# A change to a kernel

A Trainium2 kernel in raw Bass. Each change is traced through the code before it is run; then its result is given, and at the end why.

## The inputs

From the reference program:

~~~python
D_MODEL = 1024
BATCH = 1
SEQ = 256
DEPTH = 2
CHUNK = 64
Q_BLOCK = 128
NORM_EPS = 1e-6
RWKV_HEADS = 8
RWKV_HEAD_DIM = 64
RWKV_WIDTH = RWKV_HEADS * RWKV_HEAD_DIM
DECAY_LORA = 64
ICLR_LORA = 64
GATE_LORA = 128
DECAY_SCALE = math.exp(-0.5)
LNX_EPS = 64e-5
MLA_HEADS = 8
Q_LORA = 384
KV_LORA = 256
QK_NOPE = 64
QK_ROPE = 32
V_HEAD = 64
ROPE_THETA = 10000.0
D_FF = 2816
N_EXPERTS = 8
TOP_K = 2
D_FF_EXPERT = 3584
N_DENSE = (DEPTH + 1) // 2
N_MOE = DEPTH // 2
SHIFT_SIZES = (RWKV_WIDTH, RWKV_WIDTH, RWKV_WIDTH, DECAY_LORA, ICLR_LORA, GATE_LORA)
REST_SIZES = (Q_LORA, KV_LORA, QK_ROPE, D_MODEL, D_MODEL)
SHIFT_WIDTH = sum(SHIFT_SIZES)
IN_WIDTH = SHIFT_WIDTH + sum(REST_SIZES)
HEAD_DIM = 64
A_HEADS = 8
IDX_HEADS = 4
IDX_DIM = 64
TOPK_MAX = 256
B_HEADS = 4
B_VDIM = 2 * HEAD_DIM
D_A = A_HEADS * HEAD_DIM
D_B = B_HEADS * B_VDIM
FFN_HIDDEN = -(-8 * D_MODEL // (3 * 256)) * 256
EPS = 1e-6
DENSE_Q_BLOCK = 128
SPARSE_Q_BLOCK = 32
POS_OFFSET_MAX = 4096
def setup_inputs(seed=0):
    out = dict(first_inputs(seed))
    for name, value in second_inputs(seed + 1).items():
        if name != "x":
            out[name + "_2"] = value
    return out
def setup_inputs(seed=0):
    import zlib
    import numpy as np
    out = dict(_drawn_inputs(seed))
    spreads = {}
    factors = {'a0': 3.275,
     'k_k': 4.222,
     'lnx_g': 3.534,
     'lnx_b': 4.752,
     'q_norm': 7.506,
     'kv_norm': 3.501,
     'router_b': 3.096,
     'a_q_norm_2': 8.0,
     'a_k_norm_2': 8.0,
     'idx_k_norm_2': 3.684,
     'b_q_norm_2': 4.416,
     'b_k_norm_2': 4.991,
     'b_subln_2': 3.488}
    for name, (base, spread) in spreads.items():
        noise = np.random.default_rng([zlib.crc32(name.encode()), seed]).standard_normal(out[name].shape)
        drawn = base * np.exp(spread * noise) if base else spread * noise
        out[name] = __import__('jax').numpy.asarray(drawn.astype(out[name].dtype))
    for name, factor in factors.items():
        out[name] = (out[name] * factor).astype(out[name].dtype)
    return out
~~~

## The kernel

This version passes the check below. Parts that the changes do not touch are left out, as marked.

~~~python
import math
from contextlib import ExitStack
import numpy as np
import concourse.bass as bass
import concourse.mybir as mybir
F32 = mybir.dt.float32
I32 = mybir.dt.int32
ALU = mybir.AluOpType
ACT = mybir.ActivationFunctionType
AX = mybir.AxisListType
P = 128
T = 256
TT = T // P
D = 1024
KD = D // P
# ... lines 16 to 22 left out
SHIFT_M = 14
SHIFT_W = SHIFT_M * P
FF = 2816
FF_E = 3584
EXPERTS = 8
FW = 256
SLOTS = 6
NB = 4
# ... lines 31 to 37 left out
STRIP = 32
# ... lines 39 to 47 left out
LATE = NS * STRIP - 3 * STRIP
FE = 512
CHUNKS_E = FF_E // FE
WIDE = 5
WAYS = 512
# ... lines 53 to 103 left out
    def put(name, a, rows=slice(0, P)):
# ... lines 105 to 145 left out
class Turns:
    def __init__(self, n):
        self.n, self.pos, self.done, self.per = n, 0, [0] * n, 0
    def next(self):
        b = self.pos % self.n
        self.pos += 1
        k = self.done[b]
        self.done[b] += 1
        return b, k, self.per
    def start(self, per):
        self.pos = -(-self.pos // self.n) * self.n
        self.before, self.per = list(self.done), per
# ... lines 158 to 160 left out
        self.done = [b + trips * (d - b) for b, d in zip(self.before, self.done)]
def build(nc, A, out):
    ctx = ExitStack()
    with ctx:
        def sb(name, shape, dt=F32):
            return ctx.enter_context(nc.sbuf_tensor(name, shape, dt))
        def sem(name):
            return ctx.enter_context(nc.semaphore(name))
        ring = sb("ring", [P, SLOTS, 2048])
# ... lines 170 to 176 left out
        sh = sb("sh", [P, SHIFT_M, T])
# ... lines 178 to 194 left out
        accum = ctx.enter_context(nc.psum_tensor("accum", [P, KD, T], F32))
        area = [b[:, :] for b in bank] + [accum[:, 2 * i:2 * i + 2, :].rearrange("p j t -> p (j t)") for i in range(4)]
        ring_loaded = [sem(f"ring_loaded{i}") for i in range(SLOTS)]
# ... lines 198 to 200 left out
        dve_step, act_step = sem("dve_step"), sem("act_step")
        silu_ready = sem("silu_ready")
        acc_full = sem("acc_full")
# ... lines 204 to 212 left out
        h_ready = sem("h_ready")
# ... lines 214 to 244 left out
        x_squared, squares_added = sem("x_squared"), sem("squares_added")
        state_ready = sem("state_ready")
        tanh_w = sem("tanh_w")
        up_in = sem("up_in")
        vectors_in, vectors_first = sem("vectors_in"), sem("vectors_first")
        vectors_zeroed = sem("vectors_zeroed")
# ... lines 251 to 256 stand in the diff
            sent[name] = sent.get(name, 0) + 1
            return 1
        def counts_of(who):
# ... lines 260 to 262 left out
            def next_of(name, per=1):
                k = heard[who, name] = heard.get((who, name), 0) + per
                return k
            def read_out(key):
                b, k, per = used_banks[key]
                return drained[b], count(k + 1, per)
            def full(key):
                b, k, per = used_banks[key]
                return filled[b], count(k + 1, per)
            def stepped():
                steps[0] += 1
                return steps[0]
            return reg, count, next_of, read_out, full, stepped
        def psum_of(key):
            return area[used_banks[key][0]]
        def reader_of(key):
            return drained[used_banks[key][0]]
        W4 = w4[:, :]
        def slot4(i, n=1):
            return W4[:, i * 1024:(i + n) * 1024]
        def tiles(i, n):
            return W4[:, i * 1024:i * 1024 + n * T].rearrange("p (j t) -> p j t", t=T)
        def chunk_heads(i):
            return slot4(i)[:, 0:512].rearrange("p (h t) -> p h t", t=64)
        def c(name, lo=0, hi=None):
# ... lines 288 to 317 left out
        Z4, T4, Loff = [chunk_heads(2), chunk_heads(15)], [chunk_heads(3), chunk_heads(14)], [chunk_heads(6), chunk_heads(1)]
# ... lines 319 to 324 left out
        bon = tiles(19, 4)
        yT, ysq = tiles(14, 4), tiles(15, 4)
        sq = h
        MV = sh[:, 0:4, :].rearrange("p (a b) t -> p a (b t)", a=TT)
        U = sh[:, 4:8, :].rearrange("p (a b) t -> p a (b t)", a=TT)
        sqk, rsk, sqa, rsy = tiles(16, 4), tiles(17, 4), tiles(0, 5), tiles(18, 4)
        rs = tiles(2, 8)
        mrg1 = tiles(12, 8)
        qraw, qsin, qrot, krot = tiles(0, 8), tiles(2, 8), tiles(4, 8), tiles(6, 8)
        mvn = slot4(8).rearrange("p (a n) -> p a n", a=TT)
        sm1, pb1, pT1 = (slot4(i)[:, 0:768].rearrange("p (b n) -> p b n", b=2) for i in (9, 10, 1))
        oT1 = tiles(15, 4)
        tmp1 = tiles(16, 4)
# ... lines 338 to 343 stand in the diff
        wide = [ring[:, 2 * i:2 * i + 2, :].rearrange("p a n -> p (a n)") for i in range(3)] + \
            [W4[:, wide_at + 4096 * i:wide_at + 4096 * (i + 1)] for i in range(2)]
        h_nat = sg[:, 0:8, :].rearrange("p (a k) t -> p a (k t)", a=TT)
        pick_in = sh[:, 0:6, :].rearrange("p j t -> p (j t)").rearrange("p (a s) -> p a s", a=TT)
        pick_out = sh[:, 6:12, :]
# ... lines 349 to 354 left out
        def hidT(j, lo, hi):
            return h[:, 2 * j:2 * j + 2, :].rearrange("p m t -> p (m t)")[:, lo:hi] if j < 4 else \
# ... lines 357 to 380 left out
        keys, ranks, ids, key_of, left, most, more, need = (words(8) for _ in range(8))
        upto, before, base, nth_at, nth_rank = (words(8) for _ in range(5))
# ... lines 383 to 403 left out
        def _(pe):
            reg, count, next_of, read_out, full, stepped = counts_of("pe")
            banks, beside, slots = Turns(NB), ([3], [0] * 4), Turns(SLOTS)
            release, wide_release = [], []
            def mm(o, lhsT, rhs, start=True, stop=True, last=False, skip=False):
                ins = nc.tensor.matmul(o, lhsT, rhs, start=start, stop=stop, skip_group_check=skip)
                if wide_release and not last:
                    ins.then_inc(wide_used[wide_release.pop(0)], 1)
                elif release and not last:
                    ins.then_inc(ring_used[release.pop(0)], 1)
                return ins
# ... lines 415 to 430 left out
            def take_at(key, b):
                if b >= NB:
                    k = beside[1][b - NB]
                    beside[1][b - NB] += 1
                else:
                    k = banks.done[b]
                    banks.done[b] += 1
                used_banks[key] = b, k, 0
                if k:
                    pe.wait_ge(drained[b], k)
                return area[b], filled[b]
            def piece(kc, n=None):
                s, k, per = slots.next()
                n = n or 2048 // kc
                pe.wait_ge(ring_loaded[s], count(k + 1, per) * 16)
                return s, (lambda k0, lo, hi: ring[:, s, k0 * n + lo:k0 * n + hi])
# ... lines 447 to 450 left out
            def sumsq(tag, groups, src=sq, take=take):
                pe.wait_ge(squared, next_of("squared"))
                for g, js in enumerate(groups):
                    t, f = take(tag + (g,))
                    contract(t[:, 0:T], len(js), lambda k: ones[:, :], lambda k: src[:, js[k], :]).then_inc(f, 1)
            def sums(tag, mat, n, src, take=take):
# ... lines 457 to 476 left out
            def attention(tag, q_of, k_of, v_of, rows, take_scores, beside=None, first=None):
# ... lines 478 to 497 left out
                for hd in range(n):
# ... lines 499 to 512 left out
                    mm(t[rows(hd), P:T], v_of(hd, 1), pT[:, hd % 2, T:T + P], False, True, last=True,
                       skip=True).then_inc(f, 1)
# ... lines 515 to 524 left out
            def first_norm_sums(tag):
                place = []
                def pair(p):
                    if p == 0:
                        place.extend(take(tag + (0,)))
                    t, f = place
                    pe.wait_ge(x_squared, next_of("x_squared"))
                    for k in (2 * p, 2 * p + 1):
                        ins = mm(t[:, 0:T], ones[:, :], sq[:, k, :], k == 0, k == KD - 1, last=k == KD - 1)
                    if p == 3:
                        ins.then_inc(f, 1)
# ... lines 536 to 551 left out
            def norm_sums(tag, take=take, single=False):
                def pair(p):
                    if p < 3:
                        return
                    t, f = zeroed_columns(tag + (0,), take)
                    one_ = ones[:, 0:1]
                    if single:
                        pe.wait_ge(squares_added, next_of("squares_added"))
                        column_sums(t, 0, sq, one_)
                        pe.wait_ge(x_squared, next_of("x_squared", 4))
                        column_sums(t, 6, sq, one_)
                        pe.wait_ge(x_squared, next_of("x_squared"))
                    else:
                        pe.wait_ge(squares_added, next_of("squares_added"))
                        column_sums(t, 0, sq, one_)
                        column_sums(t, 1, sq, one_)
                        pe.wait_ge(x_squared, next_of("x_squared", 3))
                        column_sums(t, 4, sq, one_)
                        column_sums(t, 5, sq, one_)
                        pe.wait_ge(x_squared, next_of("x_squared"))
                        column_sums(t, 6, sq, one_)
                        pe.wait_ge(x_squared, next_of("x_squared"))
                    column_sums(t, 7, sq, one_, True).then_inc(f, 1)
                    norm_rows(tag, 2, take)
                    keep_busy(4 if tag[0] in ("n1", "n2") else 2)
                return pair
            def two_norm_sums():
                def pair(p):
                    if p < 3:
                        return
                    (t0, f0), (t1, f1) = zeroed_columns(("nf", 0)), zeroed_columns(("m1", 0, 0))
                    keep_busy(8)
                    pe.wait_ge(squares_added, next_of("squares_added"))
                    for k, squares in ((0, 6), (6, 2), (7, 2)):
                        pe.wait_ge(x_squared, next_of("x_squared", squares))
                        column_sums(t1, k, sq, c("eps", 0, 1))
                        ins = column_sums(t1, k, sqg, ones[:, 0:1], k == 7)
                    ins.then_inc(f1, 1)
                    for k in (0, 6, 7):
                        ins = column_sums(t0, k, sq, ones[:, 0:1], k == 7)
                    ins.then_inc(f0, 1)
                    norm_rows(("m1", 0), 2)
                    norm_rows(("nf",), 6)
                return pair
            def normed_h(k):
                pe.wait_ge(h_ready, next_of("h_ready"))
                return h[:, k, :]
            def project_tile(tag, kt, src, at, held):
# ... lines 600 to 604 left out
                contract(t[:, 0:T], kt, lambda k: w(k, m * P, m * P + P), lambda k: src[:, k, :]).then_inc(f, 1)
                if m == 16 // kt - 1:
                    release.append(s)
            def project(tag, kt, src, pair=None, parts=None):
                def part(at, k):
                    if parts and at == 0:
                        pe.wait_ge(parts, next_of("merged"))
                    return src[:, k, :]
                n = 2048 // kt
                for q in range(D // n):
                    s, w = piece(kt)
                    for m in range(n // P):
                        at = q * (n // P) + m
                        t, f = take(tag + (at,))
                        contract(t[:, 0:T], kt, lambda k: w(k, m * P, m * P + P), lambda k: part(at, k)).then_inc(f, 1)
# ... lines 620 to 624 left out
            def ffn_up(key, first):
                s1, w1 = piece(8)
                s3, w3 = piece(8)
                for m in range(2):
                    t, f = take(key + (m,))
                    for half, w in ((0, w1), (1, w3)):
                        for k in range(KD):
                            moving = normed_h(k) if first and m == half == 0 else h[:, k, :]
                            ins = mm(t[:, half * T:half * T + T], w(k, m * P, m * P + P), moving,
                                     k == 0, k == KD - 1, last=(half == 1 and k == KD - 1))
                    ins.then_inc(f, 1)
                release.extend([s1, s3])
            def ffn_down(key, b, opens=False):
                s2, w2 = piece(2)
# ... lines 639 to 644 left out
            def ffn_last(key, b, pair):
                s2, w2 = piece(2)
                for k in range(2):
                    pe.wait_ge(*read_out(key + (k,)))
                for m in range(KD):
# ... lines 650 to 652 left out
                    if m % 2:
                        ins.then_inc(acc_full, one("acc_full"))
# ... lines 655 to 668 left out
            def folded_columns():
                pe.wait_ge(*read_out(("mods",)))
                t, f = take(("mod_columns",))
                for w in range(2):
                    for m in range(2):
                        ins = mm(t[:, 24 * w + 12 * m:24 * w + 12 * m + 12], mods_rows[:, w * T + m * P:w * T + (m + 1) * P],
                                 c("pick_q"), last=True, skip=True)
                ins.then_inc(f, 1)
            def ffn(key, rows, pair):
                n, mods = FF // FW, key == ("ffn", 0)
                for i in range(n):
                    ffn_up(key + (i,), i == 0)
                    if mods and i == n - 1:
                        fold_mods()
                    if i == 0:
                        pe.wait_ge(*read_out(rows))
                    else:
                        ffn_down(key + (i - 1,), (i - 1) % 2, i == 1)
# ... lines 687 to 692 stand in the diff
                for m in range(4):
                    ins = nc.tensor.transpose(t[:, m * P:(m + 1) * P], hid_e[:, j, m * P:(m + 1) * P], ident)
                ins.then_inc(f, 1)
            def turn_picks(n):
                t, f = take_at(("picks", n), 4 + n % 2)
# ... lines 698 to 707 left out
            def experts(norm):
# ... lines 709 to 750 left out
                def weights(n, s):
                    w = wide[n % WIDE]
                    r, q = STRIPS[s]
                    if r is not None:
                        return w[:, r * WAYS:(r + 1) * WAYS]
                    if q < NJ:
                        return w[:, bass.ds(way[q] * WAYS, WAYS)]
                    return copies[n % 2][:, q - SPARE, :]
                for n, (kind, i, k) in enumerate(PIECES):
                    first, last = (k == 0, k == KD - 1) if kind != "d" else (True, True)
# ... lines 761 to 828 left out
            first = first_norm_sums(("n1", 0))
# ... lines 830 to 841 left out
            for l in range(2):
                rest_at, mods_at, held = [0], [0], [None]
                def rest_tile():
# ... lines 845 to 850 left out
                    lo, M, at = tile
# ... lines 852 to 1092 left out
                pe.wait_ge(x_ready, next_of("x_ready", 5))
            for l in range(2):
# ... lines 1095 to 1119 left out
                def gate_tiles(tag, hd):
                    for m in GATES_AT[tag][hd + 1]:
# ... lines 1122 to 1125 left out
                        lo = m % 2 * P
                        contract(t[:, 0:T], KD, lambda k: w(k, lo, lo + P), lambda k: h[:, k, :]).then_inc(f, 1)
# ... lines 1128 to 1132 left out
                    gate_tiles("A", hd)
# ... lines 1134 to 1186 left out
                          lambda hd, kt: avn[:, kt, hd * 64:hd * 64 + 64], side, take_beside, beside_a)
                pe.wait_ge(ysub, next_of("ysub"))
                project(("ub", l), 4, oB2)
# ... lines 1190 to 1196 stand in the diff
                pe.wait_ge(x_ready, next_of("x_ready", 2))
                for a in range(TT):
                    t, f = take(("out", a, g))
# ... lines 1200 to 1203 left out
        def _(act):
            reg, count, next_of, read_out, full, stepped = counts_of("act")
            def fn(o, i, f, **kw):
                return nc.scalar.activation(o, i, f, **kw)
            def square_pair(p):
                fn(sq[:, 2 * p:2 * p + 2, :], x[:, 2 * p:2 * p + 2, :], ACT.Square).then_inc(x_squared, one("x_squared"))
# ... lines 1210 to 1235 left out
            def table_of_roots():
                fn(ncol[:, 9:10], ones[:, 0:1], ACT.Sqrt)
            def projected_squares(name, l):
# ... lines 1239 to 1243 left out
                for k in (6, 7):
                    act.wait_ge(*read_out((name, l, k)))
                    fn(sq[:, k, :], x[:, k, :], ACT.Square).then_inc(x_squared, one("x_squared"))
            def x_squares():
                table_of_roots()
                for p in range(3):
                    act.wait_ge(x_ready, next_of("x_ready"))
                    square_pair(p)
                for k in (6, 7):
                    act.wait_ge(x_ready, next_of("x_ready"))
                    fn(sq[:, k, :], x[:, k, :], ACT.Square).then_inc(x_squared, one("x_squared"))
            def shift_h(shifts):
                for j in range(KD):
                    act.wait_ge(scaled_h, next_of("scaled_h"))
                    fn(h[:, j, :], h[:, j, :], ACT.Identity, bias=shifts[:, j:j + 1]).then_inc(h_ready, one("h_ready"))
# ... lines 1259 to 1306 left out
            def gated_hidden(key, n):
                begun = 0
                for i in range(n):
                    for m in range(2):
                        act.wait_ge(*full(key + (i, m)))
                        t = psum_of(key + (i, m))
                        fn(sil[:, (2 * i + m) % 4, :], t[:, 0:T], ACT.Silu).then_inc(silu_ready, 1)
                        if key == ("ffn", 0):
                            used = mods_until(i - 1, 1) if m == 0 else mods_until(i, 0)
                            for at in range(begun, min(24, used + 3)):
                                begin_mod(at)
# ... lines 1318 to 1323 stand in the diff
            def mod_copy(l, i):
                act.wait_ge(mod_summed, next_of("mod_summed"))
                fn(mod_rows[l, i], accum[:, mod_at[l, i], :], ACT.Copy).then_inc(mod_copied, one("mod_copied"))
# ... lines 1327 to 1329 left out
            for b, name in enumerate(("positions", "positions_2")):
# ... lines 1331 to 1333 left out
            fn(cpad[:, 0:KD, 11], psum_of(("c",))[:, 0:KD], ACT.Silu).then_inc(reader_of(("c",)), 1)
            act.wait_ge(*read_out(("c",)))
            fn(small[:, 123:124], cpad[:, 0, 11:12], ACT.Copy).then_inc(silu_c, one("silu_c"))
            for l in range(2):
# ... lines 1338 to 1347 left out
                if l == 0:
# ... lines 1349 to 1353 left out
                    fn(small[:, 127:128], rope[:, 3, 0:1], ACT.Copy).then_inc(sines, one("sines"))
# ... lines 1355 to 1380 left out
                for i, m in enumerate([at for _, _, ms in B1_PIECES for _, _, at in ms]):
# ... lines 1382 to 1384 left out
                    if i == 2:
                        act.wait_ge(shifted, next_of("shifted"))
                        fn(sh[0:64, 12, :], sh[0:64, 12, :], ACT.Tanh).then_inc(tanh_w, one("tanh_w"))
                        fn(sh[:, 13, :], sh[:, 13, :], ACT.Sigmoid).then_inc(sig_g, one("sig_g"))
                    elif i == 4:
                        lora()
                    elif i == 6:
# ... lines 1392 to 1394 left out
                        fn(sqk[:, :, :], kk[:, :, :], ACT.Square).then_inc(squared, one("squared"))
# ... lines 1396 to 1404 left out
                def copy_out(key, dst):
                    act.wait_ge(*full(key))
                    fn(dst, psum_of(key)[:, 0:512], ACT.Copy).then_inc(reader_of(key), 1)
# ... lines 1408 to 1465 left out
                for hd in range(8):
                    half = slice(64 * (hd % 2), 64 * (hd % 2) + 64)
# ... lines 1468 to 1528 left out
            for p in range(3):
                act.wait_ge(x_ready, next_of("x_ready"))
                square_pair(p)
                fn(sqg[:, 2 * p:2 * p + 2, :], xg[:, 2 * p:2 * p + 2, :], ACT.Square).then_inc(x_squared, one("x_squared"))
            for k in (6, 7):
                act.wait_ge(x_ready, next_of("x_ready"))
                fn(sq[:, k, :], x[:, k, :], ACT.Square).then_inc(x_squared, one("x_squared"))
                fn(sqg[:, k, :], xg[:, k, :], ACT.Square).then_inc(x_squared, one("x_squared"))
            column_roots(("m1", 0, 0), 0, 2)
            column_roots(("nf", 0), 4)
            for l in range(2):
                if l:
                    column_roots(("m1", l, 0), 0)
                def head_squares(i):
                    g, n = HN_GROUPS[i]
                    fn(sq2[:, 0:n, :], qk[:, g:g + n, :], ACT.Square).then_inc(squared, one("squared"))
# ... lines 1545 to 1600 left out
                for _, n, kind in B2_PIECES:
# ... lines 1602 to 1623 left out
                    else:
                        for m in range(2):
                            act.wait_ge(*full(("tr", l, kind + m)))
                            nc.scalar.activation(qk[:, kind + m, :], psum_of(("tr", l, kind + m))[:, 0:T], ACT.Copy
# ... lines 1628 to 1633 left out
                act.wait_ge(*read_out(("B", l, "o", 2)))
                act.wait_ge(*read_out(("B", l, "o", 3)))
                fn(sq2[:, :, :], oB2[:, :, :], ACT.Square).then_inc(squared, one("squared"))
# ... lines 1637 to 1643 stand in the diff
            for g in range(2):
                for a in range(TT):
                    act.wait_ge(*full(("out", a, g)))
                    nc.scalar.activation(h[:, 2 * (2 * a + g):2 * (2 * a + g) + 2, :].rearrange("p j t -> p (j t)"), psum_of(("out", a, g))[:, 0:512], ACT.Copy
                                         ).then_inc(reader_of(("out", a, g)), 1)
# ... lines 1649 to 1654 left out
        def _(dve):
            reg, count, next_of, read_out, full, stepped = counts_of("dve")
            gates = Turns(1)
            V = nc.vector
            def tt(o, a, b, op):
                return V.tensor_tensor(o, a, b, op)
# ... lines 1661 to 1664 left out
            MUL, ADD, SUB = ALU.mult, ALU.add, ALU.subtract
# ... lines 1666 to 1673 left out
            def rows_of(key):
                rows = key[:-1] + ("rows",)
                dve.wait_ge(*full(rows))
                return psum_of(rows)[:, 0:T]
            def rows_read(key):
                rows = key[:-1] + ("rows",)
                at = 8 if key[0] != "nf" else 10
                V.tensor_copy(ncol[:, at:at + 1], psum_of(rows)[:, 0:1]).then_inc(reader_of(rows), 1)
            def full_norm(key, dst, gains, done, name, first=False):
# ... lines 1683 to 1687 left out
                for j in range(KD):
                    stt(dst[:, j, :], x[:, j, :], gains[:, j:j + 1], by, MUL, MUL).then_inc(done, one(name))
                if not first:
                    rows_read(key)
            def add_squares(p, both=False, more=1, until=2):
                tiles = [sq, sqg] if both else [sq]
                if p == 0 or p > until:
                    return
                dve.wait_ge(x_squared, next_of("x_squared", len(tiles) * (2 if p == 1 else 1)))
# ... lines 1697 to 1708 left out
                    next_of("x_squared", more * len(tiles))
# ... lines 1710 to 1771 left out
            def pick(s, m, k, gt_, eq_, cum_, st):
# ... lines 1773 to 1781 left out
                V.tensor_tensor_scan(cum_, c("reset")[:, 1:2].to_broadcast([P, n]), eq_, 0.0, MUL, ADD).then_inc(dve_step, 1)
# ... lines 1783 to 1789 left out
            def part_of_mod(n):
                b = n % 3
                dve.wait_ge(mod_loaded[b], (n // 3 + 1) * 16)
                for k in range(KD):
                    w, by, to = mod_in[b][:, k * T:(k + 1) * T], cpad[:, k, 11:12], mod_part[:, n, :]
# ... lines 1795 to 1808 left out
            def gated_hidden(key, n):
                parts = 0
                for i in range(n):
                    for m in range(2):
# ... lines 1813 to 1815 left out
                        _, k, per = gates.next()
                        dve.wait_ge(silu_ready, count(k + 1, per))
                        tt(hid[:, i % 2, m, :], t[:, T:2 * T], sil[:, b, :], MUL).then_inc(reader_of(key + (i, m)), 1)
                        if key == ("ffn", 0):
                            for at in range(parts, mods_until(i, m)):
                                part_of_mod(at)
# ... lines 1822 to 1827 stand in the diff
                    t, y = psum_of(("ed", i, k, j)), y_of(j)[:, k % 2 * 512:(k % 2 + 1) * 512]
                    if i or k > 1:
                        dve.wait_ge(*read_out(("ed", i, k - 2, j) if k > 1 else ("ed", i - 1, k + 6, j)))
# ... lines 1831 to 1837 left out
            def twice(ap):
                return ap.unsqueeze(1).to_broadcast([P, TT] + list(ap.shape[1:]))
# ... lines 1840 to 1848 left out
            def on_picks(a, static, dyn, own, op):
                shape = [P, NSTAT // 3, 3, STRIP]
                dst = static_slots(pick_in[:, a, :]).rearrange("p j (c i) -> p j c i", i=STRIP)
                rows = dst if own else c("row").unsqueeze(1).unsqueeze(1).to_broadcast(shape)
                first = tt(dst, rows, static[:, a, :].rearrange("p (j c) -> p j c", c=3).unsqueeze(3).to_broadcast(shape), op
# ... lines 1854 to 1856 left out
                dst = first_slots(pick_in[:, a, :])
                tt(dst, dst if own else over(c("row"), NJ), each(dyn[:, a, 0:NJ], STRIP), op)
                dst = pick_in[:, a, LATE:].rearrange("p (s i) -> p s i", i=STRIP)
                return tt(dst, dst if own else over(c("row"), 3), each(dyn[:, a, NJ:NDYN], STRIP), op)
            def route():
                index = c("index")
                ts(unpicked, picked, -UNSEL, UNSEL + 1.0, MUL, ADD).then_inc(selected, one("selected"))
                dve.wait_ge(selected, sent["selected"])
# ... lines 1865 to 1887 left out
                dve.wait_ge(grouped, sent["grouped"])
# ... lines 1889 to 1933 left out
            dve.wait_ge(cpad_zeroed, sent["cpad_zeroed"])
# ... lines 1935 to 2254 left out
            for l in range(2):
                if l:
                    full_norm(("m1", l, 0), h, col2(l, "attn_norm", 0, 8), h_ready, "h_ready")
                else:
# ... lines 2259 to 2261 left out
                    for j in range(KD):
                        stt(h[:, j, :], xg[:, j, :], col2(0, "attn_norm", j), by, MUL, MUL
                            ).then_inc(h_ready, one("h_ready"))
# ... lines 2265 to 2272 left out
                    for b in range(2):
                        tt(small[:, 8 + b:9 + b], small[:, 5 + 2 * b:6 + 2 * b], small[:, 4 + 2 * b:5 + 2 * b], SUB).then_inc(dve_step, 1)
# ... lines 2275 to 2277 left out
                def selection_scores(lo, hi, a):
                    s = sc[:, lo:hi]
                    ts(s, rl[:, 0, lo:hi], iwt[:, a, 0:1]).then_inc(dve_step, 1)
                    dve.wait_ge(dve_step, stepped())
                    for hd in range(1, 4):
                        stt(s, rl[:, hd, lo:hi], iwt[:, a, hd:hd + 1], s, MUL, ADD).then_inc(dve_step, 1)
                        dve.wait_ge(dve_step, stepped())
                    tt(s, s, c("causal", lo, hi), ADD).then_inc(dve_step, 1)
                    dve.wait_ge(dve_step, stepped())
                    V.tensor_copy(wk[:, lo:hi], s).then_inc(dve_step, 1)
                    dve.wait_ge(dve_step, stepped())
                m8 = small[:, 48:56]
                def selection_rounds(lo, hi, first, last):
                    for r in range(first, last):
                        V.max(m8, wk[:, lo:hi]).then_inc(dve_step, 1)
                        dve.wait_ge(dve_step, stepped())
                        if r < K_SEL // 8 - 1:
                            V.match_replace(wk[:, lo:hi], m8, wk[:, lo:hi], GONE).then_inc(dve_step, 1)
# ... lines 2296 to 2316 left out
                for part, (g, n) in enumerate(HN_GROUPS):
# ... lines 2318 to 2324 left out
                    dve.wait_ge(headscaled, sent["headscaled"])
# ... lines 2326 to 2366 left out
                for m in range(KD):
                    dve.wait_ge(*full(("wo2", l, m)))
                    t = psum_of(("wo2", l, m))
                    tt(x[:, m, :], t[:, 0:T], x[:, m, :], ADD).then_inc(reader_of(("wo2", l, m)), 1)
                    if m in (4, 6):
# ... lines 2372 to 2384 stand in the diff
            reg, count, next_of, read_out, full, stepped = counts_of("sp")
            slots, wide_until = Turns(SLOTS), {}
            def load(src, kc, n):
                s, k, per = slots.next()
                if k or per:
                    sp_.wait_ge(ring_used[s], k + reg[0] * per if per else k)
                if s in wide_until:
                    sp_.wait_ge(wide_used[s // 2], wide_until.pop(s))
                sp_.dma_start(ring[:, s, 0:kc * n].rearrange("p (c n) -> p c n", c=kc), src).then_inc(ring_loaded[s], 16)
            def rows(w):
                return w.rearrange("(c p) n -> p c n", p=P)
            def matrix(w, kt):
                n = 2048 // kt
                for q in range(D // n):
                    load(rows(w)[:, :, q * n:(q + 1) * n], kt, n)
            def modulation(l, i, first=0, last=12):
                for q in range(first, last):
                    load(rows(A["ada_w"][l, i])[:, :, q * 256:(q + 1) * 256], 8, 256)
            def ffn_pieces(n, w1, w3, w2):
                def down(q):
                    load(w2[q * FW:(q + 1) * FW, :].rearrange("(c p) n -> p c n", p=P), 2, D)
                for q in range(n):
                    load(rows(w1)[:, :, q * FW:(q + 1) * FW], 8, FW)
                    load(rows(w3)[:, :, q * FW:(q + 1) * FW], 8, FW)
                    if q:
                        down(q - 1)
# ... lines 2411 to 2416 stand in the diff
                for i, (at, n, _) in enumerate(B1_PIECES):
                    if l == 0 and i == 3:
                        modulation(0, 0, MOD_NOW)
                    load(rows(A["w_in"][l])[:, :, at:at + n], 8, n)
                tile, mods = 0, 0
                for what in FILL_ALL:
                    if what == "R":
                        if tile % 2 == 0:
                            at, n, _ = B1_REST[tile // 2]
                            load(rows(A["w_in"][l])[:, :, at:at + n], 8, n)
# ... lines 2427 to 2438 left out
                else:
                    sp_.wait_ge(ids_ready, next_of("ids_ready"))
                    for n, (kind, i, k) in enumerate(PIECES):
# ... lines 2442 to 2444 left out
                        if n < SLOTS // 2:
                            for half in (2 * n, 2 * n + 1):
                                sp_.wait_ge(ring_used[half], slots.done[half])
# ... lines 2448 to 2451 left out
                        for r in range(EXPERTS):
                            if kind == "d":
                                row = i * FE + k // 2 * P
                                for to, col in ((n - 1) % WIDE, 0), (n % WIDE, WAYS):
                                    src = A["moe_w2"][0, bass.ds(expert[r], 1), row:row + P, col:col + WAYS]
                                    sp_.dma_start(wide[to][:, r * WAYS:(r + 1) * WAYS], src.rearrange("o p n -> p (o n)")
                                                  ).then_inc(wide_loaded[to], 16)
                            else:
                                to = n % WIDE
                                src = A["moe_w1" if kind == "g" else "moe_w3"][0, bass.ds(expert[r], 1), k * P:(k + 1) * P, i * FE:(i + 1) * FE]
                                sp_.dma_start(wide[to][:, r * WAYS:(r + 1) * WAYS], src.rearrange("o p n -> p (o n)")
                                              ).then_inc(wide_loaded[to], 16)
                    for half in range(SLOTS):
                        wide_until[half] = -(-(len(PIECES) - half // 2) // WIDE)
            for l in range(2):
                for at, n, kind in B2_PIECES:
                    load(rows(A["w_in_2"][l])[:, :, at:at + n], 8, n)
                matrix(A["w_up_b_2"][l], 4)
# ... lines 2470 to 2476 stand in the diff
                r = src.shape[0] if len(src.shape) == 2 else 1
                pool.dma_start(vrow[row:row + r, v, col:col + n],
                               src if len(src.shape) == 2 else src.unsqueeze(0)
# ... lines 2480 to 2498 left out
            for l in range(2):
                if l:
                    b, k, _ = used_banks["g", 0, 3]
# ... lines 2502 to 2521 left out
            for l in range(2):
                for part, (g, n) in enumerate(HN_GROUPS):
                    pool.wait_ge(headscaled, len(HN_GROUPS) * l + part + 1)
# ... lines 2525 to 2537 left out
def kernel(**inputs):
# ... lines 2539 to 2543 left out
    arrays, A = {}, {}
    for name in _INS + ["consts"]:
        a = constants() if name == "consts" else _np.ascontiguousarray(inputs[name])
        arrays[f"in_{name}_dram"] = a
        A[name] = nc.dram_tensor(f"in_{name}_dram", a.shape, _mybir.dt.from_np(a.dtype), kind="ExternalInput").ap()
# ... lines 2549 to 2552 left out
~~~

## The check

Each version is built for the chip and then run in the instruction-level simulator with its race detector on. The run must end, and the outputs must be finite and agree with the reference within bounds. A version can fail by a data race, a semaphore race, a deadlock, NaN or inf, wrong values, a read of memory that it has not written, or a refusal by the build. The simulator fills memory that was never written with NaN and refuses most reads of bytes that still belong to an earlier tile. The race detector takes semaphore waits and drains, with what follows from them, as order. Queue order serves between TensorE's matmuls and transposes, except in the row-tile case below; on another engine it does not order a compute instruction's write after an earlier compute instruction's read, whatever the distance. It also counts as data races, when nothing orders them, two engines on one PSUM bank and 32-partition quadrant, reads included; two matmuls from different row tiles of one tiling mode into one bank and quadrant; and two Pool instructions in which different Q7 cores both read or both write the same 16 partitions, the cores being counted from each operand's start partition. A wait on an engine's compute instruction covers its earlier compute instructions. Most reads of SBUF or PSUM bytes last written under another tensor's name are refused, padding included.

## Change 1, to the kernel above

~~~diff
--- before.py
+++ after.py
@@ -251,6 +251,8 @@
         x_in = sem("x_in")
         x_ready = sem("x_ready")
         yg_ready = sem("yg_ready")
+        weight_sums_ready, weight_sums_used = sem("weight_sums_ready"), sem("weight_sums_used")
+        token_sums_ready, first_copied = sem("token_sums_ready"), sem("first_copied")
         ysub = sem("ysub")
         sent, heard, used_banks = {}, {}, {}
         def one(name):
@@ -338,6 +340,31 @@
         kpe = tiles(17, 4)
         hid = tiles(0, 4).rearrange("p (b m) t -> p b m t", b=2)
         sil = tiles(1, 4)
+        FT = FF // P
+        hidden = tiles(0, FT)
+        hidden_sums = W4[:, FT * T:2 * FT * T]
+        h_sums = W4[:, 2 * FT * T:2 * FT * T + 2048].rearrange("p (i k t) -> p i k t", i=4, t=P)
+        sums_at = 2 * FT * T + 2048
+        weight_sums = [W4[:, sums_at + 2048 * b:sums_at + 2048 * (b + 1)] for b in range(2)]
+        parts_at = sums_at + 4096
+        parts = [W4[:, parts_at + 1024 * b:parts_at + 1024 * (b + 1)].rearrange("p (i t) -> p i t", t=P) for b in range(3)]
+        DOWN_PARTS = [(0, 4), (8, 4), (16, 3)]
+        UP_UNITS, DOWN_UNITS = 2 * (FF // FW - 1), D // FW
+        UNIT_PIECES = UP_UNITS + DOWN_UNITS * len(DOWN_PARTS)
+        def hidden_sums_of(j):
+            k0, half = DOWN_PARTS[j]
+            return hidden_sums[:, k0 * T:k0 * T + 4 * half * P].rearrange("p (i k t) -> p i k t", i=4, t=P)
+        def halves_of_tokens(src, half):
+            lo, hi = src[:, 0:half, :], src[:, half:2 * half, :]
+            return lo[:, :, 0:P], lo[:, :, P:T], hi[:, :, 0:P], hi[:, :, P:T]
+        def weight_sums_of(n, half):
+            return weight_sums[n % 2][:, 0:4 * half * P].rearrange("p (i k t) -> p i k t", i=4, t=P)
+        def unit_of_piece(n):
+            if n < UP_UNITS:
+                return n, 0, True
+            unit, part = divmod(n - UP_UNITS, len(DOWN_PARTS))
+            return UP_UNITS + unit, part, part == len(DOWN_PARTS) - 1
+        weights_at = {}
         hgT = W4[:, 0:KD * SLOTS_E].rearrange("p (k s) -> p k s", k=KD)
         y_at = KD * SLOTS_E
         wide_at = y_at + NJ * D
@@ -687,6 +714,53 @@
                 if mods:
                     folded_columns()
                 ffn_last(key + (n - 1,), (n - 1) % 2, pair)
+            def seven_products(key, parts_of, unit):
+                (a, full_a), (b, full_b) = take_at(key + ("a",), 2 * (unit % 4)), (None, None)
+                for part, (n, half, src, sums, ready) in enumerate(parts_of):
+                    first, final = part == 0, part == len(parts_of) - 1
+                    s, w = piece(2 * half, FW)
+                    weights_at[key[0:2] + (n,)] = s, slots.done[s] * 16
+                    for name, count_ in ready:
+                        pe.wait_ge(name, count_)
+                    B11, B12, B21, B22 = halves_of_tokens(src, half)
+                    W = weight_sums_of(n, half)
+                    def product(o, left, right, opens, done=None):
+                        for k in range(half):
+                            ins = mm(o, left(k), right[:, k, :], opens and first and k == 0, final and k == half - 1,
+                                     last=done is not None and k == half - 1, skip=True)
+                        if done is not None:
+                            ins.then_inc(done, 1)
+                    A11, A12, A22 = (lambda k: w(k, 0, P)), (lambda k: w(half + k, 0, P)), (lambda k: w(half + k, P, FW))
+                    S1, S2, S3, S4 = ((lambda k, i=i: W[:, i, k, :]) for i in range(4))
+                    T1, T2, T3, T4 = (sums[:, i] for i in range(4))
+                    product(a[:, 0:P], A11, B11, True)
+                    product(a[:, P:2 * P], A12, B21, False)
+                    pe.wait_ge(weight_sums_ready, next_of("weight_sums_ready"))
+                    product(a[:, 2 * P:3 * P], S2, T2, False)
+                    product(a[:, 3 * P:4 * P], S1, T1, False, full_a if final else None)
+                    if first:
+                        b, full_b = take_at(key + ("b",), 2 * (unit % 4) + 1)
+                    product(b[:, 0:P], S3, T3, True)
+                    one("weight_sums_used")
+                    product(b[:, P:2 * P], S4, B22, False, weight_sums_used)
+                    product(b[:, 2 * P:3 * P], A22, T4, False, full_b if final else None)
+                    release.append(s)
+            def fast_ffn(key, rows, pair):
+                ffn_up(key + (0,), True)
+                pe.wait_ge(*read_out(rows))
+                summed = next_of("token_sums_ready", 1 + len(DOWN_PARTS)) - len(DOWN_PARTS)
+                for n in range(UP_UNITS):
+                    ready = [(token_sums_ready, summed)] if n == 0 else []
+                    seven_products(key + ("unit", n), [(n, KD // 2, h[:, :, :], h_sums, ready)], n)
+                for g in range(DOWN_UNITS):
+                    parts_of = []
+                    for j, (k0, half) in enumerate(DOWN_PARTS):
+                        ready = [(token_sums_ready, summed + j + 1)] if g == 0 else []
+                        parts_of.append((UP_UNITS + g * len(DOWN_PARTS) + j, half, hidden[:, k0:k0 + 2 * half, :],
+                                         hidden_sums_of(j), ready))
+                    seven_products(key + ("unit", UP_UNITS + g), parts_of, UP_UNITS + g)
+                if pair:
+                    pair(3)
             def turn_hidden(i, j):
                 pe.wait_ge(*read_out(("eu", i, j)))
                 t, f = take_at(("eht", i, j), 4 + j % 2)
@@ -1190,7 +1264,7 @@
                 pe.wait_ge(*read_out(("A", l, "o", 7)))
                 project(("ua", l), 4, oA2)
                 project(("wo2", l), 8, mrg2, norm_sums(("m2", l), take_beside, True), merged)
-                ffn(("ffn2", l), ("m2", l, "rows"), norm_sums(("m1", 1)) if l == 0 else None)
+                fast_ffn(("ffn2", l), ("m2", l, "rows"), norm_sums(("m1", 1)) if l == 0 else None)
                 if l == 0:
                     pe.wait_ge(x_ready, next_of("x_ready", 5))
             for g in range(2):
@@ -1318,6 +1392,17 @@
                             begun = max(begun, min(24, used + 3))
             def ffn(key):
                 gated_hidden(key, FF // FW)
+            def fast_ffn(key):
+                for m in range(2):
+                    act.wait_ge(*full(key + (0, m)))
+                    fn(sh[:, m, :], psum_of(key + (0, m))[:, 0:T], ACT.Silu).then_inc(silu_ready, 1)
+                for n in range(UP_UNITS + DOWN_UNITS):
+                    unit, to = key + ("unit", n), parts[n % 3]
+                    act.wait_ge(*full(unit + ("a",)))
+                    fn(to[:, 7, :], psum_of(unit + ("a",))[:, 0:P], ACT.Copy).then_inc(first_copied, one("first_copied"))
+                    if n < UP_UNITS and n % 2 == 0:
+                        act.wait_ge(*read_out(unit + ("b",)))
+                        fn(to[:, 0:4, :], to[:, 0:4, :], ACT.Silu).then_inc(silu_ready, 1)
             def copy_folded():
                 act.wait_ge(*full(("mods",)))
                 fn(mods_rows, psum_of(("mods",)), ACT.Copy).then_inc(reader_of(("mods",)), 1)
@@ -1637,7 +1722,7 @@
                 attention(("A", l), beside_a)
                 projected_squares("wo2", l)
                 column_roots(("m2", l, 0), 0)
-                ffn(("ffn2", l))
+                fast_ffn(("ffn2", l))
                 if l == 0:
                     x_squares()
             next_of("x_ready", 4)
@@ -1822,6 +1907,113 @@
                             parts = mods_until(i, m)
             def ffn(key):
                 gated_hidden(key, FF // FW)
+            def token_sums(dst, src, half):
+                B11, B12, B21, B22 = halves_of_tokens(src, half)
+                tt(dst[:, 0], B12, B11, SUB).then_inc(dve_step, 1)
+                first = stepped()
+                tt(dst[:, 2], B22, B12, SUB)
+                dve.wait_ge(dve_step, first)
+                tt(dst[:, 1], B22, dst[:, 0], SUB).then_inc(dve_step, 1)
+                dve.wait_ge(dve_step, stepped())
+                tt(dst[:, 3], B21, dst[:, 1], SUB).then_inc(token_sums_ready, one("token_sums_ready"))
+            def fast_ffn(key, add_to_x):
+                loaded = {}
+                def weights(n):
+                    _, part, _ = unit_of_piece(n)
+                    half = KD // 2 if n < UP_UNITS else DOWN_PARTS[part][1]
+                    s, until = weights_at[key + (n,)]
+                    w = ring[:, s, 0:2 * half * FW].rearrange("p (k n) -> p k n", n=FW)
+                    A11, A12 = w[:, 0:half, 0:P], w[:, half:2 * half, 0:P]
+                    A21, A22 = w[:, 0:half, P:FW], w[:, half:2 * half, P:FW]
+                    return A11, A12, A21, A22, weight_sums_of(n, half), ring_loaded[s], until
+                def first_sum(n):
+                    A11, A12, A21, A22, S, arrived, until = weights(n)
+                    dve.wait_ge(arrived, until)
+                    if n > 1:
+                        dve.wait_ge(weight_sums_used, next_of("weight_sums_used"))
+                    tt(S[:, 0], A21, A22, ADD).then_inc(dve_step, 1)
+                    loaded[n] = stepped()
+                def middle_sums(n):
+                    A11, A12, A21, A22, S, _, _ = weights(n)
+                    tt(S[:, 2], A11, A21, SUB)
+                    dve.wait_ge(dve_step, loaded[n])
+                    tt(S[:, 1], S[:, 0], A11, SUB).then_inc(dve_step, 1)
+                    loaded[n] = stepped()
+                def last_sum(n):
+                    A11, A12, A21, A22, S, _, _ = weights(n)
+                    dve.wait_ge(dve_step, loaded[n])
+                    tt(S[:, 3], A12, S[:, 1], SUB).then_inc(weight_sums_ready, one("weight_sums_ready"))
+                def from_first_bank(u):
+                    unit, to = key + ("unit", u), parts[u % 3]
+                    bank_a = psum_of(unit + ("a",)).rearrange("p (i t) -> p i t", t=P)
+                    dve.wait_ge(first_copied, next_of("first_copied"))
+                    tt(to[:, 0:6:5, :], to[:, 7:8, :].to_broadcast([P, 2, P]), bank_a[:, 1:3, :], ADD).then_inc(dve_step, 1)
+                    dve.wait_ge(dve_step, stepped())
+                    tt(to[:, 4, :], to[:, 5, :], bank_a[:, 3, :], ADD).then_inc(reader_of(unit + ("a",)), 1)
+                def seventh_product(u):
+                    unit, to = key + ("unit", u), parts[u % 3]
+                    bank_b = psum_of(unit + ("b",))
+                    dve.wait_ge(*read_out(unit + ("a",)))
+                    dve.wait_ge(*full(unit + ("b",)))
+                    tt(to[:, 3:7:3, :], to[:, 4:6, :], bank_b[:, 0:P].unsqueeze(1).to_broadcast([P, 2, P]), ADD).then_inc(dve_step, 1)
+                    loaded["seventh"] = stepped()
+                def other_quarters(u):
+                    unit, to = key + ("unit", u), parts[u % 3]
+                    dve.wait_ge(dve_step, loaded["seventh"])
+                    tt(to[:, 1:3, :], to[:, 4:7:2, :], psum_of(unit + ("b",))[:, P:3 * P].rearrange("p (i t) -> p i t", t=P),
+                       ADD).then_inc(reader_of(unit + ("b",)), 1)
+                def gated(u):
+                    _, k, _ = gates.next()
+                    dve.wait_ge(*read_out(key + ("unit", u, "b")))
+                    dve.wait_ge(silu_ready, k + 1)
+                    q = (u + 1) // 2
+                    ins = tt(hidden[:, 2 * q:2 * q + 2, :].rearrange("p j t -> p (j t)"),
+                             parts[(u - 1) % 3][:, 0:4, :].rearrange("p i t -> p (i t)"),
+                             parts[u % 3][:, 0:4, :].rearrange("p i t -> p (i t)"), MUL)
+                    for j, (k0, half) in enumerate(DOWN_PARTS):
+                        if 2 * q + 2 == k0 + 2 * half:
+                            ins.then_inc(dve_step, 1)
+                            dve.wait_ge(dve_step, stepped())
+                            token_sums(hidden_sums_of(j), hidden[:, k0:k0 + 2 * half, :], half)
+                def finished(u):
+                    if u < UP_UNITS:
+                        if u % 2:
+                            gated(u)
+                    else:
+                        dve.wait_ge(*read_out(key + ("unit", u, "b")))
+                        add_to_x(u - UP_UNITS, parts[u % 3])
+                token_sums(h_sums, h[:, :, :], KD // 2)
+                first_sum(0)
+                middle_sums(0)
+                last_sum(0)
+                for m in range(2):
+                    dve.wait_ge(*full(key + (0, m)))
+                    _, k, _ = gates.next()
+                    dve.wait_ge(silu_ready, k + 1)
+                    tt(hidden[:, m, :], psum_of(key + (0, m))[:, T:2 * T], sh[:, m, :], MUL).then_inc(reader_of(key + (0, m)), 1)
+                before = None
+                for n in range(UNIT_PIECES):
+                    u, _, final = unit_of_piece(n)
+                    more = n + 1 < UNIT_PIECES
+                    if before is not None:
+                        seventh_product(before)
+                    if more:
+                        first_sum(n + 1)
+                    if before is not None:
+                        other_quarters(before)
+                    if more:
+                        middle_sums(n + 1)
+                    if final:
+                        from_first_bank(u)
+                    if more:
+                        last_sum(n + 1)
+                    if before is not None:
+                        finished(before)
+                    before = u if final else None
+                seventh_product(before)
+                other_quarters(before)
+                finished(before)
+                next_of("weight_sums_used", 2)
             def add_y(i, k):
                 for j in range(NJ):
                     dve.wait_ge(*full(("ed", i, k, j)))
@@ -2372,13 +2564,16 @@
                         add_squares(m // 2 - 1, more=2)
                 dve.wait_ge(*read_out(("wo2", l, 7)))
                 full_norm(("m2", l, 0), h, col2(l, "ffn_norm", 0, 8), h_ready, "h_ready")
-                ffn(("ffn2", l))
-                for lo, hi in ((0, 2), (2, 4), (4, 6), (6, 7), (7, 8)) if l == 0 else ((0, 2), (2, 4), (4, 6), (6, 8)):
-                    if lo != 7:
-                        dve.wait_ge(acc_full, next_of("acc_full"))
-                    tt(x[:, lo:hi, :], x[:, lo:hi, :], accum[:, lo:hi, :], ADD).then_inc(x_ready, one("x_ready"))
-                    if l == 0 and hi == 6:
+                dve.wait_ge(h_ready, sent["h_ready"])
+                def add_to_x(g, quarters):
+                    for lo, n in ((0, 1), (1, 1)) if (l, g) == (0, 3) else ((0, 2),):
+                        m = 2 * g + lo
+                        new = quarters[:, 2 * lo:2 * lo + 2 * n, :].rearrange("p i t -> p (i t)")
+                        old = x[:, m:m + n, :].rearrange("p j t -> p (j t)")
+                        tt(old, old, new, ADD).then_inc(x_ready, one("x_ready"))
+                    if (l, g) == (0, 2):
                         add_squares(1, until=1)
+                fast_ffn(("ffn2", l), add_to_x)
                 dve.wait_ge(x_ready, sent["x_ready"])
         @block.sync
         def _(sp_):
@@ -2411,6 +2606,13 @@
                 down(n - 1)
             def ffn(w1, w3, w2):
                 ffn_pieces(FF // FW, w1, w3, w2)
+            def fast_ffn(w1, w3, w2):
+                for q in range(FF // FW):
+                    load(rows(w1)[:, :, q * FW:(q + 1) * FW], KD, FW)
+                    load(rows(w3)[:, :, q * FW:(q + 1) * FW], KD, FW)
+                for g in range(DOWN_UNITS):
+                    for k0, half in DOWN_PARTS:
+                        load(rows(w2)[:, k0:k0 + 2 * half, g * FW:(g + 1) * FW], 2 * half, FW)
             for l in range(2):
                 if l == 0:
                     modulation(0, 0, 0, MOD_NOW)
@@ -2470,7 +2672,7 @@
                 matrix(A["w_up_a_2"][l], 4)
                 matrix(A["w_out_2"][l], 8)
                 w = A["w_ffn_in_2"][l]
-                ffn(w[:, 0:FF], w[:, FF:2 * FF], A["w_ffn_out_2"][l])
+                fast_ffn(w[:, 0:FF], w[:, FF:2 * FF], A["w_ffn_out_2"][l])
         @block.gpsimd
         def _(pool):
             def vector_in(v, row, src, n=P, col=0):
~~~

### Trace

1. The hunks in order.
- Four semaphores are added: `weight_sums_ready`, `weight_sums_used`, `token_sums_ready`, `first_copied`.
- Views over W4 are added: `hidden`, `hidden_sums`, `h_sums`, two `weight_sums`, three `parts`; also `weights_at`.
- PE gains `seven_products` and `fast_ffn`, on areas 0 to 7 through `take_at`; its `ffn` call for "ffn2" is replaced.
- ACT gains `fast_ffn` (silu into `sh`, copy into `parts[..][:,7]`, silu in place), and its call is replaced.
- DVE gains token sums, weight sums, combination and gating; x is updated by `add_to_x` in place of the `acc_full` loop.
- SP gains `fast_ffn` loads, w2 by column groups.

2. Space in W4, in fp32 words. FT = 22, so `hidden` = 5632 and `hidden_sums` ends at 11264. `h_sums` ends at 13312, `weight_sums` at 17408, and `parts` at 17408 + 3072 = 20480. `tiles(19, 4)` covers words 19456 to 20480, so W4 reaches at least 20480. The views fit.

3. Algebra. With w as [k, m], the stationary k-halves give A11 = w(k<half, m lo), A12 = w(k≥half, m lo), A21 = (k<half, m hi), A22. The views in `weights` agree.
S1 = A21+A22, S2 = S1−A11, S3 = A11−A21, S4 = A12−S2. T1 = B12−B11, T2 = B22−T1, T3 = B22−B12, T4 = T2−B21 in Winograd; here index 3 holds B21 − T2, the negative.
Code: `S[:,0]`=S1, `S[:,1]`=S2, `S[:,2]`=S3, `S[:,3]`=S4; likewise `dst[:,0..3]`.
Bank a holds P1=A11B11, P2=A12B21, P6=S2T2, P5=S1T1. Bank b holds P7=S3T3, P3=S4B22, and A22·(B21−T2) = −P4.
C11=P1+P2; C12=P1+P6+P5+P3; C21=P1+P6+P7−P4; C22=P1+P6+P7+P5.

4. Combination. `to[:,7]`=P1. `to[:, 0:6:5]` are slots 0 and 5, with P1 + bank_a[1:3] giving slot 0 = C11 and slot 5 = P1+P6. Then slot 4 = P1+P6+P5. `to[:, 3:7:3]` are slots 3 and 6, = `to[:,4:6]` + P7: slot 3 = C22, slot 6 = P1+P6+P7. `to[:,1:3]` = slots 4 and 6 plus b[1:3]: slot 1 = slot 4 + P3 = C12, and slot 2 = slot 6 − P4 = C21. Slots 0 to 3 are m-low (t low, t high), m-high (t low, t high), which flattens to two tiles of 256. Correct.

5. Accumulation flags. In bank a only the first matmul of product one has `start`: `opens and first and k == 0`. Bank b opens on S3T3. Other products find clear bits and overwrite, which the Trainium skill's PSUM page describes as the sound idiom: `first_mm` only on the first matmul of the bank. Later parts carry start=False everywhere and add. `stop` has no effect on the chip, and `skip=True` accompanies it.

6. PE counts for `release`. `release.append(s)` makes a later mm without `last` signal `ring_used`. A matmul on PE covers earlier ones, so any later mm suffices for PE reads. DVE also reads the ring weights: S4 reads A12, S2 reads A11. Could the slot be released before DVE is finished? PE waits `weight_sums_ready` for piece n before S2T2, and `last_sum` is DVE's last op on that slot. Its increment covers the earlier untagged `tt(S[:,2])`, because a wait on an engine's compute instruction covers its earlier compute instructions. The release comes after that. Closed.

7. Do releases get consumed? `done` products pass last only at k = half−1, so half ≥ 3 leaves free mm. After the final piece of layer 0 the last release waits for the norm sums' matmuls. In `product` with done, the k=half−1 mm is `last`, so no double increment. Product one with `opens` pops at k=0. Closed.

8. `weight_sums_used`. PE increments once per piece on S4B22, after S1, S2 and S3 are read (S4 too). DVE waits it for n>1: first wait at n=2 asks count 1, which is piece 0, matching buffer n%2. UNIT_PIECES = 20 + 4·3 = 32; waits for n=2..31 are 30, then `next_of(..., 2)` makes 32. Layer 1 begins at 33 for its piece 2, but PE's piece 0 of layer 1 is number 33. Right. For layer 1 pieces 0 and 1 write without the wait; the layer-0 uses were covered by banks b being full. `one("weight_sums_used")` keeps `sent` in step, harmless.

9. Python order: `weights_at[key[0:2] + (n,)]` is set in the PE block and read in DVE's `weights` as `key + (n,)` with key ("ffn2", l). PE is the first block printed. `slots.done[s] * 16` after next() is k+1; `piece` itself waits `count(k + 1, per) * 16`. If per is 0, these agree. With per nonzero, `count` may add a register term; but `Turns.start(per)` belongs to loops, and after the loop ends `self.done` is rewritten to absolute values; SP's load also tests `if k or per`. `per` is 0 from `Turns.__init__` unless `start` is called, and no printed line calls it; `take_at` uses per 0 throughout.

10. `take_at` banks. `take_at(key + ("a",), 2 * (unit % 4))` gives 0, 2, 4, 6, and b gives 1, 3, 5, 7. NB = 4, so banks 0 to 3 use `banks.done` and 4 to 7 use `beside`. `ffn_up` uses `take` for two banks, from `banks.pos`. `take_at` does not advance pos, yet done is consistent per bank. Each wait is `drained[b] ≥ k`, all earlier users drained.
Drained increments per use: bank a by DVE's slot-4 op; bank b by `other_quarters`. One each. ACT's P1 read of bank a precedes through `first_copied`. Filled: one each (`full_a` on final, `full_b` on final).
A single-engine semaphore question: `filled` is only PE. `drained[b]` is raised by DVE or ACT, or by PE in `keep_busy`, each after the previous use is drained.

11. PSUM bank conflict: ACT reads bank a after full a; DVE waits `first_copied` before reading it. PE is by then writing bank b, a different bank. Area 4 to 7 are pairs of accum tiles, 2·256·4 = 2048 bytes, one bank each. Fine. Accum was taken in earlier phases through `take_beside`, also counted.

12. ACT's `to[:,7]` write: to = parts[n%3], last read by unit n−3's `from_first_bank`, which reads slot 7. ACT waits full a of unit n. PE's unit n took bank after drained of n−4 only. Is ACT at n ordered after DVE's read of n−3? PE unit n waited `weight_sums_ready` for its piece; DVE's `last_sum(n)` is issued after `from_first_bank(n−1)`, and its increment covers those. Full a of n follows it. Closed. Race of DVE's own: `to[:,0:6:5]` of unit u overwrites slots 0 and 5 of unit u−3's buffer, slot 0 read by `gated` or `add_to_x` and slot 5 by `seventh_product`, on DVE. Queue order does not order a write after an earlier read, but waits on later dve_steps cover them. Silu by ACT reads slots 0:4 of unit n even and gated waits `silu_ready`. Closed.

13. Silu for n even up: unit 0 is w1 of q=... SP loads after q=0: w1 q1 (unit 0), w3 q1 (unit 1). gated(1) has q=1, uses parts[0] silu and parts[1]. Good; unit 19 gives q=10, tiles 20 and 21. ACT order: at n=0 it waits `read_out` b of unit 0, which DVE issues while processing piece 1: `seventh_product(0)`, `first_sum(2)`, `other_quarters(0)`. `first_sum(2)` waits used of piece 0, from PE, before full b. No cycle. In `from_first_bank(1)` DVE waits `first_copied` 2, which ACT issues after silu 0; silu needs `other_quarters(0)`, issued before. Closed.

14. Deadlock in seven_products: PE piece n+1 waits `weight_sums_ready`; `last_sum(n+1)` follows `from_first_bank(n)`, needing full a of n and ACT's `first_copied`, and `seventh_product(n−1)`. Fine. For unit 4, bank 0 needs a of unit 0 drained. Fine. Loads: SP n+1 in a 6-slot ring. Fine.

15. Down parts: (0,4) uses tiles 0 to 7, (8,4) 8 to 15, (16,3) 16 to 21. Token sums trigger when 2q+2 = k0+2half: q=3 (8), q=7 (16), q=10 (22). PE's `summed`: per layer 4 increments, next_of 4 −3 =1 for h, then +1..+3. `hidden_sums_of`: offsets 0, 1024, 2048 words against `4*half*P` = 2048 words for half 4. But k0*T with T=256 gives 0, 2048, 4096, plus 1536 = 5632. Fine.
Deadlock at unit 20: PE waits token sums of parts at g=0; part 2 needs gated(19). DVE `finished(19)` is in the loop for n=20, after `first_sum(21)`, `middle_sums(21)`, and `last_sum(21)`. `final` is false for n=20, so no from_first_bank. `first_sum(21)` waits used 20 = piece 19. Closed. In n=21, `first_sum(22)` waits piece 20 used, which needs part 0 sums, done at q=3. PE part 0 reads `hidden` itself, ordered by these sums. Closed.

16. Token sums hazards: `dst[:,2]` untagged, covered by the last. `hidden` writes by `gated` of earlier q before token sums read: only the q=3, q=7 and q=10 ops' dve_steps, which cover earlier ones. `hidden[:,0:2]` likewise. h writes: `dve.wait_ge(h_ready, sent["h_ready"])`. Closed.

17. Reuse of W4 bytes at entry. `token_sums(h_sums...)` writes words 11264 to 13312, which is `slot4(11)` and `tiles(12..)` territory; the tiles there were read by PE and DVE. DVE waited `full_norm` of m2, after all wo2 products. `hidden[:, 0:2]` waits full. ACT's `sh` 0 and 1: `full(key+(0,m))`. Names: all under w4. Layer-2 names (oB2, mrg2, sq2) lie in left-out lines, and `project(wo2)` finishing on PE covers PE readers; ACT's roots precede the norm.

18. x_ready counts. Layer 0: old five increments at (0,2),(2,4),(4,6),(6,7),(7,8); new g=0,1,2 give one each, g=3 gives two: five. Layer 1: four, as before. `add_squares(1, until=1)` after g=2 as before. ACT's `x_squares` consumes 3+2. But x += reads x: `add_squares` unaffected. PE `pair(3)` calls `norm_sums` on `take`, waits `squares_added`; `take` follows banks.pos, counts in done. `sq = h`: x_squares writes h, by ACT, at x_ready. Does PE or DVE still read h? ACT's first square comes after g=0's x_ready, in DVE order after up units; PE read h in up units, and DVE's wait on unit 20's b covers them. Closed. Old code's h holds hidden? no: `hid` is in W4.

19. x_ready in `add_to_x` reading `parts`: `dve.wait_ge(*read_out(b))` precedes. For l=1, the final transposes wait `x_ready` as before. The output writes `h[:, ...]` after x_ready, PE done with h. `acc_full` has no remaining layer-2 increments, nor waits; earlier heard/sent counts are separate.

20. `gates.next()`: per 0 if `gates.start` was not used; the old code used `count(k + 1, per)` and new waits `k + 1`. Per layer: 2 + 10 uses of gates; ACT increments 2 + 10. Consistent. `first_copied` 24 per layer both.

21. Operand rules: one PSUM input per tt: bank_a with `to` slot, yes; bank_b broadcast in1 with parts, yes; S and T all SBUF. All start at partition 0.

22. Precision: Winograd in fp32 roughly multiplies rounding by a small factor; values are not shown to be extreme. Selection (top-k) in layer 1 could notice small shifts, but the reference tolerance must already allow kernel ordering differences.

23. Weighing: nothing fails on the printed lines. The riskiest access is ACT's write of `parts[n % 3][:, 7]`, closed by `last_sum` after `from_first_bank` and PE's wait on `weight_sums_ready`. Residual risk is the left-out W4 users at entry and rounding. The forecast is a pass.

Verdict before the run: it passes the check (chance of passing: 77 in 100).

### Result

The version deadlocked.

~~~text
DeadlockException: Deadlock detected!
simulate(): machine quiescent with 65 timeline(s) still parked — deadlock:
  core 0 I-12039: parked on SemWait { wait: SyncWait { sync_type: semaphore, id: 205, ant_name: Some("weight_sums_ready"), wait_mode: sem_ge_imm, wait_value: Some(32), wait_reg: None }, receive_overhead_ns: 29 }
  core 0 I-15419: parked on SemWait { wait: SyncWait { sync_type: semaphore, id: 118, ant_name: Some("filled6"), wait_mode: sem_ge_imm, wait_value: Some(122), wait_reg: None }, receive_overhead_ns: 8 }
[cut]
~~~

## Trying a fix

PE is parked on `weight_sums_ready` at 32, the count of piece 31 in layer 0. The wait on `filled6` at 122 is likely ACT's for bank a of unit 23, which PE fills in that piece. DVE's line is cut. In the loop at n = 29, `last_sum(30)` gives count 31, then `finished(22)` calls `add_to_x(2)`, whose added `add_squares(1, until=1)` waits for two `x_squared` increments. ACT sends them in `x_squares`, after `fast_ffn` and so after unit 23's bank a. That bank needs `last_sum(31)`, behind DVE's wait: a cycle of three engines. Formerly ACT had left the FFN before DVE added to x. The repair must put this wait behind the last weight sums and `from_first_bank(23)`. The start of `add_to_x(3)` is there, and keeps the order of x_ready and x_squared counts.

~~~diff
--- before.py
+++ after.py
@@ -2567,4 +2567,6 @@
                 dve.wait_ge(h_ready, sent["h_ready"])
                 def add_to_x(g, quarters):
+                    if (l, g) == (0, 3):
+                        add_squares(1, until=1)
                     for lo, n in ((0, 1), (1, 1)) if (l, g) == (0, 3) else ((0, 2),):
                         m = 2 * g + lo
@@ -2572,6 +2574,4 @@
                         old = x[:, m:m + n, :].rearrange("p j t -> p (j t)")
                         tt(old, old, new, ADD).then_inc(x_ready, one("x_ready"))
-                    if (l, g) == (0, 2):
-                        add_squares(1, until=1)
                 fast_ffn(("ffn2", l), add_to_x)
                 dve.wait_ge(x_ready, sent["x_ready"])
~~~

`add_to_x(3)` runs after the piece loop, when all weight sums are sent and DVE has already seen unit 23's `first_copied`. ACT is then free for `x_squares`, and the three `x_ready` increments it needs first are sent. No count changes, and the squares are still added before x tiles 6 and 7 are announced. The remaining risk is a second fault hidden by the deadlock, in the handover to the next norm, the reuse of W4 or rounding. Chance of passing: 77 in 100.

The patched version passed the check.

The pass confirms that the early `add_squares` wait was the fault; the patched version was not run on a chip. The patch cures it, since DVE now sends `last_sum(31)` before it waits for ACT's squares.

"The repair must put this wait behind the last weight sums and `from_first_bank(23)`" is false twice: `last_sum(31)` alone suffices on DVE, since ACT's copy needs nothing later from DVE, and ACT could instead square the pairs before its last bank-a wait.

## Why change 1 failed

A wait may not stand ahead of the work that its own signaller needs to reach the signal. Each engine reaches its waits in the order of its own block, so the printed order decides. Before the change, DVE called `add_squares` after its whole FFN, when ACT had no FFN work left. A chip would hang too: the hang page of the Trainium skill lists an unsatisfiable set of semaphore waits.

The trace in hindsight. Step 18 went wrong: "`add_squares(1, until=1)` after g=2 as before" and "`add_squares` unaffected". It counted `x_ready` but never asked where ACT stands when DVE waits on `x_squared`.

The printed loop of ACT's `gated_hidden` waited for up-projection banks only. The change put the call inside DVE's loop over the pieces, while ACT's `fast_ffn` also waits on every down unit. The printed lines of `add_squares`, ACT's `fast_ffn(("ffn2", l))` followed by `x_squares()`, and the loop order in DVE's `fast_ffn` showed it.

Steps 13 to 15 tested deadlock around units 0, 4 and 20, and step 14 closed "PE piece n+1 waits `weight_sums_ready`" without the tail, where `finished` can itself block. Step 23's "nothing fails on the printed lines" is therefore false.

To carry over. When a change moves a wait, or puts new waits ahead of the signal that it awaits, find where the awaited engine issues its increment and which waits precede it there; trace that through the last trips, not only the first and middle ones.
